# A change to a kernel

A Trainium2 kernel in raw Bass. Each change is traced through the code before it is run; then its result is given, and at the end why.

## The inputs

From the reference program:

~~~python
D_MODEL = 1024
BATCH = 1
SEQ = 512
DEPTH = 1
NSA_HEADS = 8
NSA_KV_GROUPS = 2
NSA_HEAD_DIM = 64
CMP_BLOCK = 32
CMP_STRIDE = 16
CMP_HIDDEN = 128
SEL_BLOCK = 64
SEL_TOPK = 8
WINDOW = 512
Q_BLOCK = 128
GLA_HEADS = 4
GLA_DK = 64
GLA_DV = 128
GLA_CHUNK = 64
GLA_LOWRANK = 16
GLA_TAU = 16.0
D_FF = 2816
EPS = 1e-6
NEG_INF = -1e30
FORCE = 1e9
NSA_Q_W = NSA_HEADS * NSA_HEAD_DIM
NSA_KV_W = NSA_KV_GROUPS * NSA_HEAD_DIM
GLA_K_W = GLA_HEADS * GLA_DK
GLA_V_W = GLA_HEADS * GLA_DV
D_MIX = NSA_Q_W + GLA_V_W
IN_SPLITS = (NSA_Q_W, NSA_KV_W, NSA_KV_W, NSA_KV_W, NSA_KV_W, NSA_KV_W, NSA_KV_W, NSA_HEADS * 3, GLA_K_W, GLA_K_W, GLA_V_W, GLA_V_W, GLA_LOWRANK)
D_IN_PROJ = sum(IN_SPLITS)
D_POOL = D_MODEL
POOL_GROUPS = 4
POOL_GROUP_DIM = D_POOL // POOL_GROUPS
POOL_WINDOWS = (2, 4, 8, 16)
D_MLSTM = D_MODEL
MLSTM_HEADS = 4
HEAD_DIM = D_MLSTM // MLSTM_HEADS
N_DIRS = 2
CONV_WIDTH = 5
CHUNK = 128
N_BRANCHES = 2
NEG_INIT = -1e30
_drawn_inputs = setup_inputs
def setup_inputs(seed=0):
    out = dict(first_inputs(seed))
    for name, value in second_inputs(seed + 1).items():
        if name != "x":
            out[name + "_2"] = value
    return out
def setup_inputs(seed=0):
    import zlib
    import numpy as np
    out = dict(_drawn_inputs(seed))
    spreads = {}
    factors = {'ffn1_norm': 3.915,
     'nsa_pe_k': 64.0,
     'nsa_pe_v': 32.961,
     'gla_norm': 21.793,
     'ffn2_norm': 5.996,
     'conv_qk_b_2': 8.0,
     'b_igate_2': 51.494,
     'nsa_w1_k': 5.354,
     'nsa_w2_k': 5.082}
    for name, (base, spread) in spreads.items():
        noise = np.random.default_rng([zlib.crc32(name.encode()), seed]).standard_normal(out[name].shape)
        drawn = base * np.exp(spread * noise) if base else spread * noise
        out[name] = __import__('jax').numpy.asarray(drawn.astype(out[name].dtype))
    for name, factor in factors.items():
        out[name] = (out[name] * factor).astype(out[name].dtype)
    return out
~~~

## The kernel

This version passes the check below. Parts that the changes do not touch are left out, as marked.

~~~python
from contextlib import ExitStack
import concourse.bass as bass
import numpy as np
from concourse import mybir
F32 = mybir.dt.float32
F32R = mybir.dt.float32r
I32 = mybir.dt.int32
ALU = mybir.AluOpType
ACT = mybir.ActivationFunctionType
AX = mybir.AxisListType
P = 128
T = 512
D = 1024
DC = D // P
TT = T // P
# ... lines 16 to 19 left out
NH, NG, DH = 8, 2, 64
HPG = NH // NG
CMP_BLOCK, CMP_STRIDE, CMP_HID = 32, 16, 128
NCMP = (T - CMP_BLOCK) // CMP_STRIDE + 1
NC32 = NCMP + 1
GH, GDK, GDV, GC = 4, 64, 128, 64
LOWR = 16
MH, MD, MC = 4, 256, 128
NCH = T // MC
VW = MD + 1
# ... lines 30 to 32 left out
MT_KC, MT_VC, MT_GATE, MT_GK, MT_GQ, MT_Q, MT_VS, MT_VW, MT_KS, MT_KW, MT_GR, MT_GV = (
    0, 1, 2, 3, 5, 7, 11, 12, 13, 14, 15, 19)
MTILES = 23
def kept(t):
    return t if t < MT_Q else t - HPG
RING = 3
# ... lines 39 to 42 left out
HALF_BANK, ADD_BANK = 5, 7
# ... lines 44 to 50 left out
U_PROJ = U_FFN1 + FFN_UNITS
U_MIXOUT = U_PROJ + MTILES
U_FFN2 = U_MIXOUT + DC
V_UNITS = DC // 2
U_VALUES = (U_FFN2 + FFN_UNITS, U_FFN2 + FFN_UNITS + V_UNITS + 1)
U_GATES = U_VALUES[0] + V_UNITS
HEAD_UNITS = 8
U_HEADS = U_VALUES[1] + V_UNITS
# ... lines 59 to 63 left out
U_OUT = U_PA + 2 * DC
NUNITS = U_OUT + DC
# ... lines 66 to 83 left out
class Chain:
    def __init__(self, engine, sem):
        self.engine, self.sem, self.n, self.offset = engine, sem, 0, 0
    def link(self, instruction):
        self.n += 1
        instruction.then_inc(self.sem, 1)
        self.engine.wait_ge(self.sem, self.n + self.offset)
# ... lines 91 to 95 left out
def build(nc, dram, out):
    with ExitStack() as ctx:
        def sb(name, shape, dt=F32, scope=ctx):
            return scope.enter_context(nc.sbuf_tensor(name, shape, dt))
        def sem(name):
            return ctx.enter_context(nc.semaphore(name))
        ps = ctx.enter_context(nc.psum_tensor("ps", [P, 8, T], F32))
        x = sb("x", [P, DC, T])
        h_hi = sb("h_hi", [P, DC, T], F32R)
        h_lo = sb("h_lo", [P, DC, T], F32R)
        w_raw = sb("w_raw", [P, 2, D])
        w_hi = sb("w_hi", [P, 2, D], F32R)
        w_lo = sb("w_lo", [P, 2, D], F32R)
# ... lines 109 to 124 left out
        ident, ones = c_("ident"), c_("ones")
# ... lines 126 to 137 left out
        mixer = ExitStack()
        own = ExitStack()
        queries = sb("queries", [P, HPG, T], F32, own)
        own.close()
        o_hi = sb("o_hi", [P, HPG, T], F32R, mixer)
        own = ExitStack()
# ... lines 144 to 146 left out
        own = ExitStack()
# ... lines 148 to 151 left out
        gel_four, pc_t = pc_t[:, NG, 0:NG * HPG * NC32].rearrange("p (g n) -> p g n", g=NG), pc_t[:, 0:NG, :]
        own = ExitStack()
        gtmp = sb("gtmp", [P, 8, T], F32, own)
        own.close()
        prob_t = sb("prob_t", [P, 4, T], F32, mixer)
        bias = sb("bias", [P, NG, T], F32, mixer)
        beyond = sb("beyond", [P, 2, T], F32, mixer)
        biases_of = [bias, beyond]
        proj = sb("proj", [P, MTILES - HPG, T], F32, mixer)
# ... lines 161 to 167 stand in the diff
        c_sum = sb("c_sum", [P, TT * NH], F32, mixer)
        nmax, psum_l = c_max[:, 0:4 * RING], c_sum[:, 0:4 * RING]
        decay = sb("decay", [P, 2, T], F32, mixer)
        gv_tok = sb("gv_tok", [P, TT, GH * GDV], F32, mixer)
        intra = sb("intra", [P, 2, 2, P], F32, mixer)
        state = sb("state", [P, 2, 2, GDV], F32, mixer)
        mixer.close()
# ... lines 175 to 193 left out
        edge = sb("edge", [64, 5, NCH], F32, heads)
        keep_bc = sb("keep_bc", [P, 2 * MH * NCH], F32, heads)
# ... lines 196 to 211 left out
        c_score = scr[:, 0:2, :].rearrange("p a t -> p (a t)").rearrange(
# ... lines 213 to 222 left out
        gated_v = proj[:, kept(MT_GR):kept(MT_GR) + GH, :]
# ... lines 224 to 258 left out
        go_turned, go_done, go_hi, go_lo = sem("go_turned"), sem("go_done"), sem("go_hi"), sem("go_lo")
        raw_full = [sem("raw_full0"), sem("raw_full1")]
        w_hi_done, w_lo_done = sem("w_hi_done"), sem("w_lo_done")
# ... lines 262 to 285 left out
        PER_J = len(BATCH_PARTS)
        NBATCH = HPG * PER_J
        def parts_of(n):
            at, found = 0, []
            for i, (b, qt) in enumerate(BATCH_PARTS[n % PER_J]):
                w = (qt + 1) * P
                found.append((i, b, qt, at, w))
# ... lines 293 to 297 left out
        def column(n, i, g):
            return 4 * (n % RING) + 2 * i + g
        HEADS_OF = [(h, h // 2, h % 2) for h in range(GH)]
# ... lines 301 to 307 stand in the diff
        kt_ready, kt_done = sem("kt_ready"), sem("kt_done")
        sel_done = sem("sel_done")
        sc_ready, nm_ready, dlog_done = sem("sc_ready"), sem("nm_ready"), sem("dlog_done")
# ... lines 311 to 338 left out
        def chunk_of(s, d):
            return s if d == 0 else NCH - 1 - s
        def stream(c):
            return hn_lo_done, c + 1
# ... lines 343 to 349 stand in the diff
            return ps[:, SQUARE_BANKS[c], :] if n == 0 and c in SQUARE_BANKS else scr[:, c, :]
        def head_bank(j, core):
            return j % 2 if core else OPENING_BANKS[j]
# ... lines 353 to 359 left out
        def unit(c, per=0, i=0):
            assert per % 2 == 0
            return c + per * i, c // 2 + per // 2 * i, c % 2
        @block.sync
        def _(sp):
# ... lines 365 to 367 left out
            def weights(u):
                sp.dma_start(w_raw[:, u, :], dram["units"][u]).then_inc(raw_full[u], 16)
# ... lines 370 to 375 left out
            for u in range(2, 4):
                sp.wait_ge(w_lo_done, u - 1)
                sp.dma_start(w_raw[:, u % 2, :], dram["units"][u]).then_inc(raw_full[u % 2], 16)
            sp.dma_start(const[:, FIRST_CONST:], dram["const"][:, FIRST_CONST:]).then_inc(rest_in, 16)
            with sp.Fori(2, (NUNITS + 1) // 2) as i:
                for slot in range(2):
                    sp.wait_ge(w_lo_done, 2 * i + slot - 1)
                    sp.dma_start(w_raw[:, slot, :],
                                 dram["units"][bass.ds(2 * i + slot, 1)].rearrange("u p n -> p (u n)")
                                 ).then_inc(raw_full[slot], 16)
# ... lines 386 to 393 left out
        def _(pool):
            def tail(u, slot):
                pool.wait_ge(w_hi_done, u + 1)
                nc.gpsimd.tensor_tensor(w_lo[:, slot, :], w_raw[:, slot, :], w_hi[:, slot, :].bitcast(F32),
                                        ALU.subtract).then_inc(w_lo_done, 1)
            def tails(first, end):
                if first % 2:
                    tail(first, 1)
                    first += 1
                with pool.Fori(first // 2, end // 2) as i:
                    for slot in range(2):
                        tail(2 * i + slot, slot)
                if end % 2:
                    tail(end - 1, 0)
            tail(0, 0)
            tail(1, 1)
            pool.wait_ge(w_hi_done, 3)
            nc.gpsimd.tensor_tensor(third_lo, w_raw[:, 0, :], third_hi.bitcast(F32), ALU.subtract).then_inc(w_lo_done, 1)
# ... lines 412 to 414 left out
            pool.wait_ge(gsq_done, GH * TT)
            nc.gpsimd.tensor_scalar(v, y, 1.0 / GDV, EPS, ALU.mult, ALU.add).then_inc(mean_sq, 1)
            pool.wait_ge(root_bits, 1)
            nc.gpsimd.tensor_scalar(y, y, 2.0 ** -65 / 1.48, None, ALU.mult).then_inc(root_step, 1)
            for n in range(3):
# ... lines 420 to 424 left out
                nc.gpsimd.tensor_scalar(t, t, -0.5, 1.5, ALU.mult, ALU.add).then_inc(root_step, 1)
# ... lines 426 to 428 left out
            for tt in range(TT):
                own = o_tok[:, tt, :].rearrange("p (h d) -> p h d", h=GH)
# ... lines 431 to 441 stand in the diff
        @block.tensor
        def _(pe):
            def tile_unit(un, bank, hi, lo, chunks=None, first=0, amid=None, amid_at=1, home=None):
                u, _, slot = un
                pe.wait_ge(w_lo_done, u + 1)
# ... lines 447 to 458 left out
            def first_pair():
# ... lines 460 to 471 left out
                for u in range(2):
                    pe.wait_ge(w_hi_done, u + 1)
# ... lines 474 to 478 left out
                pe.wait_ge(w_lo_done, 1)
# ... lines 480 to 487 left out
                pe.wait_ge(w_lo_done, 2)
# ... lines 489 to 512 left out
            def spread_columns(bank, columns):
                for q in range(TT):
                    mm = nc.tensor.matmul(ps[:, bank, q * P:(q + 1) * P], columns[:, q:q + 1].to_broadcast([P, P]),
                                          ident, start=True, stop=True)
# ... lines 517 to 530 left out
            def ffn(u0, n, norm_of):
# ... lines 532 to 552 left out
                def down(un, kp, half, start=False, stop=False):
                    u, _, slot = un
# ... lines 555 to 643 left out
            def turn_compressed_hidden():
                pe.wait_ge(gel_done, 2)
                nc.tensor.transpose(ps[:, 1, 0:P], gel_tok, ident).then_inc(cmp_pe, 1)
            def compressed_heads():
                pe.wait_ge(gate_done, 1)
                pe.wait_ge(gel_done, 3 + NG)
# ... lines 650 to 656 left out
            def turn_state_keys():
                for m in range(2):
                    pe.wait_ge(kst_done, m + 1)
                    for tt in range(TT):
                        at = slice(tt * P, (tt + 1) * P)
                        mm = nc.tensor.transpose(ps[:, m, at], gtmp[:, 4 * m, at], ident)
                    mm.then_inc(kst_turned, 1)
            def compressed_scores():
                pe.wait_ge(proj_done, 2 + MT_Q + HPG)
# ... lines 666 to 677 stand in the diff
                    pe.wait_ge(proj_done, 2 + t + 1)
                    for tt in range(TT):
                        at = slice(tt * P, (tt + 1) * P)
                        mm = nc.tensor.transpose(ps[:, 4 + b, at], tile_(t)[:, at], ident)
                    mm.then_inc(tok_ready, 1)
            def turn_compressed():
                pe.wait_ge(cprob_done, 1)
                pe.wait_ge(tok_done, 2)
                for g in range(NG):
# ... lines 687 to 706 left out
            def attention():
# ... lines 708 to 736 left out
                def linear_scores(tt):
                    tok = slice(tt * P, (tt + 1) * P)
                    if tt == 0:
                        pe.wait_ge(gv_copied, GH)
# ... lines 741 to 834 left out
            def head_values(half):
                for n in range(V_UNITS):
                    u, _, slot = unit(U_VALUES[half] + n)
                    pe.wait_ge(w_lo_done, u + 1)
                    for kk in range(2):
# ... lines 840 to 842 left out
                        for tt in range(TT):
# ... lines 844 to 851 left out
                            mm = nc.tensor.matmul(acc, h_hi[:, k, tok], w_lo[:, slot, at], start=False, stop=(k == DC - 1))
# ... lines 853 to 855 left out
            def turn_rows():
                pe.wait_ge(row_args, 1)
                pe.wait_ge(row_exp, 1)
                for n, (src, bank) in enumerate(((rows_of[3][0:64], 5), (rows_of[2][0:64], 6), (raw_f, 4))):
                    for c in range(NCH):
# ... lines 861 to 878 stand in the diff
                            pe.wait_ge(values_out, 2 * TT)
                        tile_unit(unit(U_HEADS + j, HEAD_UNITS, h), head_bank(j, core), n_hi, n_lo,
                                  stream if not core and j == 0 else None)
                    for i in () if units else GATE_B_AT[j]:
                        pe.wait_ge(ev_done, HEAD_UNITS * MH + i + 1)
# ... lines 884 to 931 left out
                def turn_outputs():
                    for c in range(NCH):
                        pe.wait_ge(hn_tok_done, NCH * p + c + 1)
# ... lines 935 to 963 left out
            def pooled():
# ... lines 965 to 981 left out
                for n in range(2):
                    u, _, slot = unit(U_MIX2 + n)
# ... lines 984 to 999 left out
            def output():
# ... lines 1001 to 1006 left out
                for k, tt, half, part in pieces:
                    u, _, slot = unit(U_OUT + k)
# ... lines 1009 to 1046 left out
        def _(act):
            def head(un):
                u, turn, slot = un
                act.wait_ge(raw_full[slot], 16 * (turn + 1))
                act.wait_ge(unit_done, u - 1)
                nc.scalar.activation(w_hi[:, slot, :], w_raw[:, slot, :], ACT.Copy).then_inc(w_hi_done, 1)
            def load_root():
                nc.scalar.activation(spare[:, :], c_("one"), ACT.Sqrt)
# ... lines 1055 to 1128 left out
            def project():
# ... lines 1130 to 1143 left out
                for u in range(MTILES):
# ... lines 1145 to 1161 left out
                    elif u == 9:
                        act.wait_ge(cmp_pe, 2)
                        nc.scalar.activation(gel[:, 0, 0:NG * NCMP], ps[:, 1, 0:NG * NCMP], ACT.Copy).then_inc(gel_done, 1)
                        for g in range(NG):
                            own = ps[:, 1, 64 + g * NCMP:64 + g * NCMP + NC32].unsqueeze(1).to_broadcast([P, HPG, NC32])
# ... lines 1167 to 1187 left out
            def duplicate():
                act.wait_ge(proj_done, 2 + 2)
                for s in range(2):
                    for g in range(NG):
                        for half in range(2):
                            act.dma_start(dup[half * DH:(half + 1) * DH, 2 * s + g, :],
                                          tile_(MT_KC + s)[g * DH:(g + 1) * DH]).then_inc(dup_in, 16)
# ... lines 1195 to 1213 left out
            def exponent(n):
                for i, b, qt, at, w in parts_of(n)[1]:
                    for g in range(NG):
                        own, col = prob[:, 2 * (n % RING) + g, at:at + w], column(n, i, g)
# ... lines 1218 to 1220 left out
            def attention():
# ... lines 1222 to 1230 left out
                def linear_squares(tt):
                    act.wait_ge(o_copied, tt + 1)
                    for k in range(GH):
                        at = slice(k * P, (k + 1) * P)
                        nc.scalar.activation(square_junk[:, at], o_tok[:, tt, at], ACT.Square,
                                             accum_out=g_col[:, tt * GH + k:tt * GH + k + 1]).then_inc(gsq_done, 1)
                def linear_head(h):
                    act.wait_ge(go_done, TT)
                    nc.scalar.activation(h_hi[:, 4 + h, :], gated_v[:, h, :], ACT.Copy).then_inc(go_hi, 1)
                for n in range(NBATCH):
                    if n == 0:
                        linear_values(2)
# ... lines 1243 to 1260 stand in the diff
                    if c < HPG:
                        raw_head(n, c, gain)
                    squares(n, c, c + 1)
                act.wait_ge(unit_done, u0 + DC)
                for c in range(HPG, DC):
                    raw_head(n, c, gain)
                head(unit(u0 + DC + 1))
# ... lines 1268 to 1305 left out
            def row_exponentials():
                act.wait_ge(edge_done, 1)
                nc.scalar.activation(edge[:, 4, :], edge[:, 4, :], ACT.Exp).then_inc(edge_exp, 1)
# ... lines 1309 to 1314 left out
            def mlstm(h, units=True, core=True):
                p = h - 1
                def take(j, dst, func):
                    act.wait_ge(unit_done, U_HEADS + HEAD_UNITS * h + j + 1)
                    if dst is None:
                        dst = merged[:, bass.ds(2 * h + j - 4, 1), :].rearrange("p a t -> p (a t)")
                    nc.scalar.activation(dst, ps[:, head_bank(j, core), :], func).then_inc(ev_done, 1)
# ... lines 1322 to 1329 left out
                def centre(j):
                    act.wait_ge(unit_done, U_HEADS + HEAD_UNITS * h + j + 1)
                    if core or j >= 2:
                        act.wait_ge(qk_done, 4 * h + j - 1)
                    at = (2 * h + j if j < 2 else 2 * h + DC + j - 2) * CONV + CONV // 2
# ... lines 1335 to 1341 stand in the diff
                        centre(j)
                        take(j, qk_pad[:, j % 2, CONV // 2:CONV // 2 + T], ACT.Copy)
                    elif j < 6:
# ... lines 1345 to 1358 left out
                def root():
                    act.wait_ge(hsq_done, NCH * p + NCH)
# ... lines 1361 to 1367 left out
                before = {1: [lambda: decays(0), lambda: decays(1)], 6: [squared, root], HEAD_UNITS: [y_head]}
                for j in range(HEAD_UNITS + 1):
                    for part in before.get(j, ()) if core else ():
                        part()
# ... lines 1372 to 1377 stand in the diff
                        scale_x(2 * j - 5)
                    for i in () if units else GATE_B_AT_ACT[j]:
                        head(unit(U_GB + i + 2))
                        act.wait_ge(unit_done, U_GB + i + 1)
                        if i == 6:
                            act.wait_ge(y_done, Y_FREE + 2 * MH)
                        nc.scalar.activation(merged[:, i, :], ps[:, i % 2, :], ACT.Sigmoid,
                                             bias=p_("b_merge", DC + i, DC + i + 1)).then_inc(ev_done, 1)
# ... lines 1386 to 1401 left out
            def pooled():
# ... lines 1403 to 1407 left out
                for j in range(DC):
# ... lines 1409 to 1414 left out
                    nc.scalar.activation(u_pad[:, j % 2, 8:8 + T], ps[:, 2 + j % 2, :], ACT.Copy).then_inc(ev_done, 1)
# ... lines 1416 to 1418 left out
                    for tt in range(TT):
                        at = slice(tt * P, (tt + 1) * P)
                        ins = nc.scalar.activation(x[:, j, at], ps[:, 4 + j % 4, at], ACT.Copy, scale=x_col[:, tt:tt + 1])
                    ins.then_inc(xt_done, 1)
                for j in range(DC):
                    head(unit(U_POOL + DC + j + 2))
                    act.wait_ge(unit_done, U_POOL + DC + j + 1)
                    nc.scalar.activation(silu_z[:, j, :], ps[:, 2 + j % 2, :], ACT.Silu).then_inc(ev_done, 1)
# ... lines 1427 to 1429 left out
                for n in range(2):
                    head(unit(U_MIX2 + n + 2))
                    for c in range(4 * n, 4 * n + 4):
                        act.wait_ge(y_done, Y_FREE + 2 * MH + c + 1)
# ... lines 1434 to 1456 left out
            link = Chain(act, act_chain).link
# ... lines 1458 to 1495 left out
        def _(dve):
            chain = Chain(dve, dve_chain)
# ... lines 1498 to 1501 left out
            def add_square(n, c):
# ... lines 1503 to 1508 left out
                ins = nc.vector.tensor_tensor(scr[:, 0, :], scr[:, 0, :], square_of(n, c), ALU.add)
                if c < DC - 1:
                    chain.link(ins)
                else:
                    ins.then_inc(sqsum_done, 1)
# ... lines 1514 to 1525 left out
            def ffn(u0, n, norm_of, gain):
# ... lines 1527 to 1529 left out
                with dve.Fori(0, FT // 2) as i:
                    chain.enter(i, 2)
                    for f in range(2):
                        dve.wait_ge(unit_done, u0 + 4 * i + 2 * f + 1)
                        nc.vector.tensor_tensor(silu[:, f, :], ps[:, 4 + 2 * f, :], r_row[:, :], ALU.mult
                                                ).then_inc(scaled_done, 1)
                        dve.wait_ge(unit_done, u0 + 4 * i + 2 * f + 2)
# ... lines 1537 to 1542 left out
                        nc.vector.tensor_tensor(hid_lo[:, at, :].rearrange("p a t -> p (a t)"), hid[:, f, :],
                                                hid_hi[:, at, :].rearrange("p a t -> p (a t)").bitcast(F32),
                                                ALU.subtract).then_inc(hid_lo_done, 1)
                    chain.leave(FT // 2)
                for half in range(2):
                    for d in range(4 * half, 4 * half + 4):
                        if d % 4 < 3:
                            dve.wait_ge(down_done, 6 * n + 3 * half + d % 4 + 1)
                        else:
                            dve.wait_ge(unit_done, u0 + 2 * FT + (half + 1) * (FT // 2))
                        nc.vector.scalar_tensor_tensor(x[:, d, :], ps[:, d, :], 0.5, x[:, d, :],
                                                       ALU.mult, ALU.add).then_inc(x_done, 1)
# ... lines 1555 to 1560 left out
            def take(first, end):
                for u in range(first, end):
                    dve.wait_ge(unit_done, U_PROJ + u + 1)
                    if MT_GQ <= u < MT_Q + HPG:
                        dst = queries[:, u - MT_Q, :] if u >= MT_Q else tile_(u)
                        ins = nc.vector.scalar_tensor_tensor(dst, ps[:, project_bank(u), :], DH ** -0.5, r_row[:, :],
                                                             ALU.mult, ALU.mult)
                    else:
                        ins = nc.vector.tensor_tensor(tile_(u), ps[:, project_bank(u), :], r_row[:, :], ALU.mult)
                    ins.then_inc(proj_done, 1)
# ... lines 1571 to 1577 stand in the diff
                take(0, 5)
                dve.wait_ge(dup_in, 8 * 16)
                for s in range(2):
                    for half in range(2):
                        r = slice(half * DH, (half + 1) * DH)
                        for part in range(2):
                            tok = dup[r, 2 * s:2 * s + 2, :].rearrange("p g (n c) -> p c g n", c=16)
                            src = tok[:, half:16:2, :, part:part + NCMP]
                            pos = p_("pe", s * 16 + part * 8, s * 16 + part * 8 + 8)[r].unsqueeze(2).unsqueeze(3)
                            ins = nc.vector.tensor_tensor(rows[r, s, part * 8:part * 8 + 8, :, :], src,
                                                          pos.to_broadcast([DH, 8, NG, NCMP]), ALU.add)
                    ins.then_inc(rows_done, 1)
                    take(5 + s, 6 + s)
                for m in range(2):
# ... lines 1592 to 1594 left out
                    nc.vector.tensor_tensor_scan(s[3], c_("keep"), s[2], 0.0, ALU.mult, ALU.add).then_inc(b_done, 1)
# ... lines 1596 to 1604 left out
                for m in range(2):
# ... lines 1606 to 1608 left out
                    nc.vector.tensor_tensor(s[0], k_in[:, m, :], s[2], ALU.mult).then_inc(kst_done, 1)
                    dve.wait_ge(eb_done, 2 * m + 2)
                    nc.vector.tensor_tensor(k_in[:, m, :], k_in[:, m, :], s[1], ALU.mult)
# ... lines 1612 to 1618 stand in the diff
                for m in range(2):
                    dve.wait_ge(kst_turned, m + 1)
                    nc.vector.tensor_copy(kst_tok[:, :, m * P:(m + 1) * P],
                                          ps[:, m, :].rearrange("p (q d) -> p q d", q=TT)).then_inc(kst_copied, 1)
                take(12, 13)
# ... lines 1624 to 1633 stand in the diff
                    return v.unsqueeze(2).to_broadcast([P, TT * NH, NC32])
                chain.link(nc.vector.tensor_reduce(c_max[:, :], sc3, AX.X, ALU.max))
                nc.vector.tensor_tensor(sc3, sc3, rep_(c_max[:, :]), ALU.subtract).then_inc(cexp_ready, 1)
# ... lines 1637 to 1658 left out
            def biases(j):
                if j >= 2:
                    dve.wait_ge(neg_done, 2 * parts_before(PER_J * (j - 1)))
                for g in range(NG):
                    h = j + HPG * g
                    ins = nc.vector.tensor_scalar(biases_of[j % 2][:, g, :], c_("dist"), c_("slope")[:, h:h + 1], None,
                                                  ALU.mult)
                ins.then_inc(bias_done, 1)
# ... lines 1667 to 1680 left out
            def attention():
                def finish(n):
# ... lines 1683 to 1687 left out
                    for i, b, qt, at, w in parts:
                        for g in range(NG):
                            h, col = j + HPG * g, column(n, i, g)
                            own = prob[:, 2 * (n % RING) + g, at:at + w]
# ... lines 1692 to 1694 left out
                def tail_of(j):
                    dve.wait_ge(o_hi_done, j + 1)
                    nc.vector.tensor_tensor(o_lo[:, j, :], ps[:, PV_BANK, :], o_hi[:, j, :].bitcast(F32),
                                            ALU.subtract).then_inc(o_lo_done, 1)
# ... lines 1699 to 1705 left out
                def linear_state(n):
# ... lines 1707 to 1711 left out
                    for m in range(2):
                        at = n % 2 * 2 * GDV + m * GDV
                        new, add = state[:, m, (n + 1) % 2, :], ps[:, ADD_BANK, at:at + GDV]
                        if n == 0:
                            ins = nc.vector.tensor_copy(new, add)
                        else:
                            end = n * GC + GC - 1
                            ins = nc.vector.scalar_tensor_tensor(new, state[:, m, n % 2, :], decay[:, m, end:end + 1], add,
                                                                 ALU.mult, ALU.add)
                    ins.then_inc(state_done, 1)
# ... lines 1722 to 1725 left out
                def linear_out(tt):
                    dve.wait_ge(go_turned, tt + 1)
                    dve.wait_ge(gr_done, GH)
# ... lines 1729 to 1734 stand in the diff
                        if step == 0:
                            linear_mask(tt)
                        elif step == 1:
# ... lines 1738 to 1749 left out
                for n in range(NBATCH):
# ... lines 1751 to 1754 left out
                        tail_of(n // PER_J - 1)
                    if n + 2 < NBATCH:
                        negative(n + 2)
# ... lines 1758 to 1763 stand in the diff
                    dve.wait_ge(unit_done, u0 + c + 1)
                    nc.vector.tensor_tensor(x[:, c, :], ps[:, 2 + c % 2, :], x[:, c, :], ALU.add).then_inc(x_done, 1)
                    if c < HPG:
                        raw_tail(n, c, gain)
                    if 1 <= c < DC - 1:
# ... lines 1769 to 1774 stand in the diff
                    dve.wait_ge(hn_lo_done, c - 1)
                nc.vector.scalar_tensor_tensor(ps[:, STREAM_BANKS[c % 2], :], x[:, c, :], g_both[:, c:c + 1], ps[:, 6, :],
                                               ALU.mult, ALU.mult).then_inc(hn_done, 1)
            def stream_rest(c):
                dve.wait_ge(hn_hi_done, c + 1)
                nc.vector.tensor_tensor(n_lo[:, c, :], ps[:, STREAM_BANKS[c % 2], :], n_hi[:, c, :].bitcast(F32), ALU.subtract
# ... lines 1781 to 1811 left out
            def row_ends():
# ... lines 1813 to 1824 left out
                nc.vector.tensor_tensor(kp, mb, ma, ALU.subtract).then_inc(edge_done, 1)
                def chunks(v, r):
                    return v[r].rearrange("p (c t) -> p c t", c=NCH)
                def spread(v, r):
                    return (v[r, ::-1] if r is bwd else v[r]).unsqueeze(2).to_broadcast([32, NCH, MC])
                for r in (fwd, bwd):
                    ins = nc.vector.tensor_tensor(chunks(raw_m, r), chunks(cm, r), spread(mb, r), ALU.max)
                chain.link(ins)
                for r in (fwd, bwd):
                    nc.vector.tensor_tensor(chunks(raw_i, r), spread(mb, r), chunks(raw_m, r), ALU.subtract)
                    nc.vector.tensor_tensor(chunks(rows_of[2], r), chunks(a, r), spread(ma, r), ALU.subtract)
# ... lines 1836 to 1841 stand in the diff
                    nc.vector.tensor_tensor(row[64:P, :], raw, row[0:64, :].bitcast(F32), ALU.subtract)
                for n, (dst, bank) in enumerate(((a_tok, 5), (wk_tok, 6), (floor_tok, 4))):
                    dve.wait_ge(tokrow_ready, n + 1)
                    nc.vector.tensor_copy(dst[:, :, :].rearrange("p c r -> p (c r)"), ps[:, bank, 0:NCH * 64])
                dve.wait_ge(tokrow_ready, 4)
                nc.vector.tensor_copy(keep_bc[:, :], ps[:, 7, 0:2 * MH * NCH]).then_inc(tokrow_done, 1)
                dve.wait_ge(tokrow_done, 1)
            def mlstm(h, units=True, core=True):
                p = h - 1
                def convolve(j):
                    dve.wait_ge(ev_done, HEAD_UNITS * h + j + 3)
                    acc = scr[:, 2 + j % 2, :]
                    at = (2 * h + j if j < 2 else 2 * h + DC + j - 2) * CONV
                    for k in (0, 1, 3, 4):
                        tap, w = qk_pad[:, j % 2, k:k + T], p_("conv_w")[:, bass.ds(at + k, 1)]
                        ins = nc.vector.scalar_tensor_tensor(acc, tap, w, acc, ALU.mult, ALU.add)
                        if k < CONV - 1:
                            chain.link(ins)
                    ins.then_inc(conv_done, 1)
                def gate_product(e):
                    dve.wait_ge(ev_done, HEAD_UNITS * h + 6 + e + 3)
# ... lines 1863 to 1871 left out
                def keys():
                    for d in range(2):
                        ins = nc.vector.tensor_tensor(sel[:, d, :], ident[:, bass.ds(p + 32 * d, 1)].to_broadcast([P, P]),
                                                      ident[:, bass.ds(p + 32 * d + 64, 1)].to_broadcast([P, P]), ALU.add)
                    ins.then_inc(sel_done, 1)
                    for e in range(2):
                        dve.wait_ge(kt_ready, 2 * p + e + 1)
                        nc.vector.tensor_copy(k_tok[:, :, e * P:(e + 1) * P],
                                              ps[:, 2 + e, :].rearrange("p (c d) -> p c d", c=NCH)).then_inc(kt_done, 1)
# ... lines 1881 to 1883 left out
                def decays(d):
                    dve.wait_ge(nm_ready, 2 * p + d + 1)
                    for c in range(NCH):
                        at = slice(c * MC, (c + 1) * MC)
                        ins = nc.vector.scalar_tensor_tensor(d_mat[:, d, at], ps[:, NM_BANKS[d], at], a_tok[:, c, bass.ds(p + 32 * d, 1)],
                                                             c_(("upper", "lower")[d]), ALU.add, ALU.add)
                    ins.then_inc(dlog_done, 1)
                    dve.wait_ge(in_ready, 2 * p + d + 1)
                    for e in range(2):
                        ins = nc.vector.scalar_tensor_tensor(q_sc[:, d, e, :], qk[:, e, :], MD ** -0.5, ps[:, IN_BANKS[d], :],
                                                             ALU.mult, ALU.mult)
                    ins.then_inc(qs_done, 1)
# ... lines 1896 to 1901 left out
                def step(n):
                    s, d = STEPS[n]
                    c = chunk_of(s, d)
                    if s < NCH - 1:
# ... lines 1906 to 1909 left out
                        for e in range(2):
                            new, add = c_state[:, d, e, :], ps[:, add_bank(n) + e, 0:VW]
                            if s == 0:
                                ins = nc.vector.tensor_copy(new, add)
                            else:
                                at = bass.ds(p * NCH + d * MH * NCH + s, 1)
                                ins = nc.vector.scalar_tensor_tensor(new, new, keep_bc[:, at], add, ALU.mult, ALU.add)
                        ins.then_inc(c_done, 1)
# ... lines 1918 to 1942 left out
                def y_tail():
                    for e in range(2):
                        dve.wait_ge(y_hi_done, 2 * p + e + 1)
                        at = bass.ds(2 * p + e, 1)
                        nc.vector.tensor_tensor(y_lo[:, at, :].rearrange("p a t -> p (a t)"), yb[:, e, :],
                                                y_hi[:, at, :].rearrange("p a t -> p (a t)").bitcast(F32), ALU.subtract
# ... lines 1949 to 1951 left out
                        part(*arg)
                if not core:
                    gates()
# ... lines 1955 to 1960 stand in the diff
                    return
                run(core, (keys,), (decays, 0), (decays, 1), (weigh_scores,))
                run(units, (convolve, 0))
                run(core, (step, 0), (step, 1))
                run(units, (convolve, 1))
                run(core, (step, 2), (step, 3))
                run(units, (convolve, 2))
                run(core, (step, 4), (step, 5))
# ... lines 1969 to 1972 left out
            def merge_b():
                dve.wait_ge(ev_done, HEAD_UNITS * MH + DC + 2)
# ... lines 1975 to 1979 left out
            def merge_a():
                with dve.Fori(0, DC // 2) as i:
                    chain.enter(i, 2)
                    for j in range(2):
# ... lines 1984 to 1988 left out
                        nc.vector.tensor_tensor(m, m, gate[:, j, :], ALU.add).then_inc(mg_done, 1)
                        dve.wait_ge(m_hi_done, 2 * i + j + 1)
                        nc.vector.tensor_tensor(m_lo[:, at, :], merged[:, at, :], m_hi[:, at, :].bitcast(F32),
                                                ALU.subtract).then_inc(m_lo_done, 1)
                    chain.leave(DC // 2)
            def pooled():
# ... lines 1995 to 2001 left out
                for c in range(DC):
                    g = c // 2
                    w = POOL_W[g]
                    dve.wait_ge(ev_done, EV_POOL + 2 + c + 1)
# ... lines 2006 to 2014 left out
                    nc.vector.tensor_tensor(scr[:, c, :], scr[:, c, :], u[:, 8:8 + T], ALU.subtract).then_inc(pool_done, 1)
# ... lines 2016 to 2018 left out
                for n in range(2):
                    dve.wait_ge(unit_done, U_MIX2 + n + 1)
                    dve.wait_ge(ev_done, EV_POOL + 2 + 2 * DC)
# ... lines 2022 to 2078 left out
        at, width = CONSTS[name]
# ... lines 2080 to 2153 left out
        at, width = PARAMS[name]
# ... lines 2155 to 2192 left out
~~~

## The check

Each version is built for the chip and then run in the instruction-level simulator with its race detector on. The run must end, and the outputs must be finite and agree with the reference within bounds. A version can fail by a data race, a semaphore race, a deadlock, NaN or inf, wrong values, a read of memory that it has not written, or a refusal by the build. The simulator fills memory that was never written with NaN and refuses most reads of bytes that still belong to an earlier tile. The race detector takes semaphore waits and drains, with what follows from them, as order. Queue order serves between TensorE's matmuls and transposes, except in the row-tile case below; on another engine it does not order a compute instruction's write after an earlier compute instruction's read, whatever the distance. It also counts as data races, when nothing orders them, two engines on one PSUM bank and 32-partition quadrant, reads included; two matmuls from different row tiles of one tiling mode into one bank and quadrant; and two Pool instructions in which different Q7 cores both read or both write the same 16 partitions, the cores being counted from each operand's start partition. A wait on an engine's compute instruction covers its earlier compute instructions. Most reads of SBUF or PSUM bytes last written under another tensor's name are refused, padding included.

## Change 1, to the kernel above

~~~diff
--- before.py
+++ after.py
@@ -161,7 +161,8 @@
         v_tok = sb("v_tok", [P, TT, 2, NG * DH], F32, mixer)
         gate_tok = sb("gate_tok", [P, TT, 3 * NH], F32, mixer)
         gel = sb("gel", [P, 2, NG * NC32], F32, mixer)
-        kc_t = sb("kc_t", [P, NC32], F32, mixer)
+        sb("spare_columns", [P, NC32], F32, mixer)
+        kc_both = gel[:, 1, :]
         vc_tok = sb("vc_tok", [P, NG, DH], F32, mixer)
         gel_tok = vc_tok[:, :, :].rearrange("p g d -> p (g d)")
         c_max = sb("c_max", [P, TT * NH], F32, mixer)
@@ -301,7 +302,7 @@
         x_out, x_out_pool = sem("x_out"), sem("x_out_pool")
         rows_in, row_l = sem("rows_in"), sem("row_l")
         row_args, row_exp = sem("row_args"), sem("row_exp")
-        edge_done, edge_exp = sem("edge_done"), sem("edge_exp")
+        edge_done, edge_exp, edge_laid = sem("edge_done"), sem("edge_exp"), sem("edge_laid")
         tokrow_ready, tokrow_done = sem("tokrow_ready"), sem("tokrow_done")
         ev_done = sem("ev_done")
         conv_done, qk_done = sem("conv_done"), sem("qk_done")
@@ -343,7 +344,7 @@
         def raw(n):
             return lambda c: (raw_lo_done, DC * n + c + 1)
         STREAM_BANKS = (5, 7)
-        OPENING_BANKS = (4, 6, 0, 1, 0, 1, 0, 1)
+        OPENING_BANKS = (4, 6, 0, 1, 2, 3, 0, 1)
         NM_BANKS, IN_BANKS = (7, 3), (4, 5)
         SQUARE_BANKS = {1: 1, 2: 2, 3: 3, 4: 7, 5: 0}
         def square_of(n, c):
@@ -431,11 +432,9 @@
                 pool.wait_ge(o_copied, tt + 1)
                 nc.gpsimd.tensor_tensor(own, own, g_col[:, tt * GH:(tt + 1) * GH].unsqueeze(2).to_broadcast([P, GH, GDV]), ALU.mult
                                         ).then_inc(go_scaled, 1)
-            for h in range(GH):
-                pool.wait_ge(go_hi, h + 1)
-                nc.gpsimd.tensor_tensor(h_lo[:, 4 + h, :], gated_v[:, h, :], h_hi[:, 4 + h, :].bitcast(F32), ALU.subtract
-                                        ).then_inc(go_lo, 1)
-            tails(U_MIXOUT + 2, NUNITS)
+            tails(U_MIXOUT + 2, U_FFN2 + 1)
+            pool.wait_ge(w_lo_done, U_FFN2 + 2)
+            tails(U_FFN2 + 2, NUNITS)
             for n in POOL_ADDS:
                 pool.wait_ge(sum_done, n + 1)
                 nc.gpsimd.tensor_tensor(sum_piece(n), sum_piece(n), x_piece(n), ALU.add).then_inc(x_out_pool, 1)
@@ -666,12 +665,10 @@
                 pe.wait_ge(gln_done, 2)
                 pe.wait_ge(kvc_done, 1)
                 for qt in range(TT):
-                    for h in range(NH):
-                        g, j = h // HPG, h % HPG
-                        r = slice(g * DH, (g + 1) * DH)
-                        at = (qt * HPG + j) * 32
-                        mm = nc.tensor.matmul(ps[:, 6 + g, at:at + NC32], queries[r, j, qt * P:(qt + 1) * P],
-                                              kc_t[r, :], start=True, stop=True)
+                    for j in range(HPG):
+                        at = (qt % 2 * HPG + j) * NG * NC32
+                        mm = nc.tensor.matmul(ps[:, 6 + qt // 2, at:at + NG * NC32], queries[:, j, qt * P:(qt + 1) * P],
+                                              kc_both, start=True, stop=True)
                 mm.then_inc(cmp_pe, 1)
             def turn_values():
                 for b, t in enumerate((MT_VS, MT_VW)):
@@ -861,18 +858,14 @@
                         mm = nc.tensor.transpose(ps[:, bank, c * 64:(c + 1) * 64], src[:, c * MC:(c + 1) * MC],
                                                  ident[0:64, 0:64])
                     mm.then_inc(tokrow_ready, 1)
-                pe.wait_ge(edge_exp, 1)
-                for d in range(2):
-                    for h in range(MH):
-                        r, at = 32 * d + h, (d * MH + h) * NCH
-                        mm = nc.tensor.matmul(ps[:, 7, at:at + NCH], ident[0:64, r:r + 1].to_broadcast([64, P]),
-                                              edge[:, 4, :], start=True, stop=True)
-                mm.then_inc(tokrow_ready, 1)
+                pe.wait_ge(edge_laid, 1)
+                nc.tensor.matmul(ps[:, 7, 0:2 * MH * NCH], ones[0:64, :], keep_bc[0:64, :], start=True, stop=True
+                                 ).then_inc(tokrow_ready, 1)
             def mlstm(h, units=True, core=True):
                 p = h - 1
                 def project(j):
                     if units:
-                        pe.wait_ge(ev_done, HEAD_UNITS * h + j + 1)
+                        pe.wait_ge(ev_done, HEAD_UNITS * h + (j + 1 if core or j < 4 else 4 if j < 6 else j - 1))
                         if not core and j == 0:
                             pe.wait_ge(gates_out, 1)
                         elif not core and j == 2:
@@ -1243,18 +1236,18 @@
                         linear_values(3)
                     if n + 2 < NBATCH:
                         exponent(n + 2)
+                    if n == NBATCH - 1:
+                        linear_head(0)
+                        linear_head(1)
                     copy(n)
                     if n % PER_J == 1 and n > 1:
                         head_of(n // PER_J - 1)
                     if n and n % LIN_SLOTS == 0 and n <= TT * LIN_SLOTS:
                         linear_squares(n // LIN_SLOTS - 1)
-                    if n == NBATCH - 1:
-                        linear_head(0)
-                        linear_head(1)
-                load_root()
                 for h in range(2, GH):
                     linear_head(h)
                 head_of(HPG - 1)
+                load_root()
             def to_stream(u0, n, gain):
                 for c in range(DC - 1):
                     head(unit(u0 + c + 2))
@@ -1335,7 +1328,8 @@
                     nc.scalar.activation(scr[:, 2 + j % 2, :], ps[:, head_bank(j, core), :], ACT.Copy,
                                          scale=p_("conv_w")[:, bass.ds(at, 1)])
                 def project(j):
-                    head(unit(U_HEADS + j + 2, HEAD_UNITS, h))
+                    if core or j != 3:
+                        head(unit(U_HEADS + j + 2, HEAD_UNITS, h))
                     if j < 4:
                         if j >= 2:
                             activate(j - 2)
@@ -1372,6 +1366,7 @@
                     if units and j < HEAD_UNITS:
                         project(j)
                     if not core and j == 2:
+                        head(unit(U_HEADS + 5))
                         row_exponentials()
                     if not core and 3 <= j < 7:
                         scale_x(2 * j - 6)
@@ -1571,7 +1566,6 @@
             def beside_projections():
                 nc.vector.memset(intra[:, :, :, :], 0.0)
                 nc.vector.memset(gel_tok, 0.0)
-                nc.vector.memset(kc_t[:, NCMP:], 0.0)
                 inverse(1)
                 dve.wait_ge(r_row_done, 2)
                 dve.wait_ge(rest_in, 16)
@@ -1612,7 +1606,10 @@
                     nc.vector.tensor_tensor(q_in[:, m, :], q_in[:, m, :], decay[:, m, :], ALU.mult)
                 take(10, 11)
                 dve.wait_ge(cmp_pe, 3)
-                nc.vector.tensor_copy(kc_t[:, 0:NCMP], ps[:, 4, 0:NCMP])
+                chain.link(nc.vector.memset(kc_both, 0.0))
+                for g in range(NG):
+                    r = slice(g * DH, (g + 1) * DH)
+                    nc.vector.tensor_copy(kc_both[r, g * NC32:g * NC32 + NCMP], ps[r, 4, 0:NCMP])
                 nc.vector.tensor_copy(vc_tok[:, :, :].rearrange("p g d -> p (g d)"), ps[:, 5, 0:NG * DH]
                                       ).then_inc(kvc_done, 1)
                 take(11, 12)
@@ -1624,10 +1621,11 @@
                 dve.wait_ge(cmp_pe, 4)
                 dve.wait_ge(w1_in, 32)
                 cb = cbias[:, :].rearrange("p (q h n) -> p q h n", q=TT, h=NH)
-                for g in range(NG):
-                    hs = slice(g * HPG, (g + 1) * HPG)
-                    psc = ps[:, 6 + g, :].rearrange("p (q h n) -> p q h n", q=TT, h=HPG)
-                    ins = nc.vector.tensor_tensor(c_score[:, :, hs, :], psc, cb[:, :, hs, :], ALU.add)
+                for b in range(2):
+                    psc = ps[:, 6 + b, :].rearrange("p (q h g n) -> p q h g n", q=2, h=HPG, g=NG)
+                    for g in range(NG):
+                        qs, hs = slice(2 * b, 2 * b + 2), slice(g * HPG, (g + 1) * HPG)
+                        ins = nc.vector.tensor_tensor(c_score[:, qs, hs, :], psc[:, :, :, g, :], cb[:, qs, hs, :], ALU.add)
                 chain.link(ins)
                 sc3 = c_score.rearrange("p q h n -> p (q h) n")
                 def rep_(v):
@@ -1729,6 +1727,10 @@
                     own = gated_v[:, :, tt * P:(tt + 1) * P]
                     nc.vector.scalar_tensor_tensor(own, ps[:, GO_BANKS[tt], :].rearrange("p (h t) -> p h t", h=GH), p_("g_gla"), own,
                                                    ALU.mult, ALU.mult).then_inc(go_done, 1)
+                def linear_tail(h):
+                    dve.wait_ge(go_hi, h + 1)
+                    nc.vector.tensor_tensor(h_lo[:, 4 + h, :], gated_v[:, h, :], h_hi[:, 4 + h, :].bitcast(F32), ALU.subtract
+                                            ).then_inc(go_lo, 1)
                 def linear(n):
                     tt, step = (n - 1) // LIN_SLOTS, (n - 1) % LIN_SLOTS
                     if 1 <= n <= TT * LIN_SLOTS:
@@ -1758,6 +1760,8 @@
                     if n % PER_J == 1 and n // PER_J < HPG - 1:
                         biases(n // PER_J + 1)
                     linear(n)
+                for h in range(GH):
+                    linear_tail(h)
                 tail_of(HPG - 1)
             def to_stream(u0, n, gain):
                 for c in range(DC):
@@ -1769,6 +1773,10 @@
                         add_square(n, c)
                 for c in range(HPG, DC):
                     raw_tail(n, c, gain)
+                u, _, slot = unit(u0 + DC + 1)
+                dve.wait_ge(w_hi_done, u + 1)
+                nc.vector.tensor_tensor(w_lo[:, slot, :], w_raw[:, slot, :], w_hi[:, slot, :].bitcast(F32), ALU.subtract
+                                        ).then_inc(w_lo_done, 1)
                 add_square(n, DC - 1)
             def stream_part(c):
                 if c >= 2:
@@ -1836,6 +1844,12 @@
                 chain.link(nc.vector.tensor_tensor(raw_f, b[0:64], raw_m, ALU.add))
                 nc.vector.tensor_scalar(raw_f, raw_f, -1.0, 88.0, ALU.mult, ALU.min)
                 nc.vector.tensor_scalar(raw_m, raw_m, -1.0, None, ALU.mult).then_inc(row_args, 1)
+            def lay_edges():
+                dve.wait_ge(edge_exp, 1)
+                own = ident[0:64, 0:64].rearrange("p (d r) -> p d r", d=2)[:, :, 0:MH].unsqueeze(3).to_broadcast([64, 2, MH, NCH])
+                nc.vector.tensor_tensor(keep_bc[0:64, :].rearrange("p (d h c) -> p d h c", d=2, h=MH), own,
+                                        edge[:, 4, :].unsqueeze(1).unsqueeze(1).to_broadcast([64, 2, MH, NCH]), ALU.mult
+                                        ).then_inc(edge_laid, 1)
             def row_columns():
                 dve.wait_ge(row_exp, 1)
                 for row, raw in ((row_m, raw_m), (row_i, raw_i)):
@@ -1955,6 +1969,8 @@
                     row_ends()
                     for j in range(4):
                         convolve(j)
+                        if j == 2:
+                            lay_edges()
                     row_columns()
                     gate_product(0)
                     gate_product(1)
~~~

### Trace

1. Hunks in order.
 - 161: `kc_t` becomes an unused `spare_columns` of equal size; `kc_both = gel[:, 1, :]`, [128, 64].
 - 301: adds semaphore `edge_laid`.
 - 343: `OPENING_BANKS` entries 4 and 5 become banks 2 and 3.
 - 431: Pool loses the four `go_lo` subtractions; `tails` is split around unit U_FFN2+1.
 - 666: compressed scores use K=128 against `kc_both`, in banks 6 and 7.
 - 861: eight keep matmuls become one on `ones` and `keep_bc`; PE waits on `edge_laid`; `project` gets new `ev_done` thresholds.
 - 1243: ACT runs `linear_head(0)` and `(1)` before `copy(n)`; `load_root` goes last.
 - 1335, 1372: the head of unit U_HEADS+5 moves ahead of `row_exponentials`.
 - 1571, 1612, 1624: memset removed, block-diagonal `kc_both` built, `c_score` read in the new layout.
 - 1729, 1758: DVE gains `linear_tail`.
 - 1769: DVE computes `w_lo` of unit u0+DC+1.
 - 1836, 1955: DVE gains `lay_edges`.

2. Is `kc_both` fully written, and free? NCMP=31 and NC32=32. `chain.link(nc.vector.memset(kc_both, 0.0))` covers all 64 columns and waits, so the later copies to rows 0:64, columns 0:31 and rows 64:128, columns 32:63 are ordered after it. The printed ACT write goes to `gel[:, 0, 0:NG * NCMP]`, the other half. Other uses of `gel` stand in omitted lines. PE reads after `pe.wait_ge(kvc_done, 1)`, raised by the later DVE copy to `vc_tok`, which covers these copies.

3. Do the scores land where they are read? For qt=0, j=0 the columns are 0:64 of bank 6; for qt=1, j=3, (4+3)*64=448, so 448:512 of bank 6; qt=3 ends at 512 of bank 7. Rows of group 0 multiply zeros in columns 32:64, so each 32-column piece holds one group. The read `"p (q h g n)"` with 2·4·2·32=512 is the same layout, and [128,2,4,32] matches `c_score[:, qs, hs, :]`. The values agree with the old per-group products. Each matmul starts its own disjoint columns, so none accumulates on another.

4. Opening banks. `convolve(j)` waits for `ev_done` 8h+j+3 after `take(j)`, so two increments precede head 0. For j=6, bank 0 last held j=2, whose take gives 5; the new wait is j-1=5. For j=7, 6 is needed and waited. For j=4 and 5 the banks are 2 and 3; PE passed `pe.wait_ge(values_out, 2 * TT)` at j=2. The bank choice of `head_values` is in omitted lines. In head 1, `ps[:, 2 + e, :]` receives key transposes; the waits before them are omitted, so whether ACT's take of bank 3 precedes them cannot be settled. No finding rests on it.

5. Head order on ACT: j=2 gives unit 4, then `head(unit(U_HEADS + 5))`, then j=3 skips, and j=4 gives 6. Unit 5's head waits for `unit_done` U_HEADS+4, meaning unit 3 finished. Unit 3 needs `ev_done` 4 (take 1) and the head issued at j=1, both earlier. A cycle would need `turn_rows` ahead of unit 3 on PE; that call is omitted.

6. `lay_edges` computes `keep_bc[p, d, h, c] = ident[p, 32d+h] * edge[p, 4, c]` over 64 rows. Multiplying by ones sums p, leaving edge[32d+h, 4, c], the old result; the old matmul also summed zero times the other rows, so no new NaN arises. DVE waits `edge_exp`; PE waits `edge_laid`; the final copy into `keep_bc` waits `tokrow_ready` 4, after PE's read. DVE itself reaches `lay_edges` after `convolve(2)`, whose `ev_done` 5 needs take(2), already issued before `row_exponentials`. The width of `ones` is not printed.

7. `linear_tail` has only SBUF operands and waits `go_hi` h+1, so DVE may do it. `go_lo` now has increments from DVE alone. On ACT, `linear_head(0)` waits `go_done` 4 before the last `copy(n)`. A cycle is possible only if the turning on PE follows that copy, and the PE lines are omitted. `linear_squares(3)` is issued at n=4·LIN_SLOTS, while NBATCH-1 is 4·PER_J-1, not a multiple of 4, so it comes in an earlier trip. Nothing printed closes a cycle.

8. The split of `w_lo_done`. Pool runs `tails(U_MIXOUT + 2, U_FFN2 + 1)`, whose last trip is unit U_FFN2, raising the count from U_FFN2 to U_FFN2+1. Since U_FFN2 = U_MIXOUT+DC, DVE's `unit(u0 + DC + 1)` for u0=U_MIXOUT is U_FFN2+1, the unit Pool skips. Pool then waits for U_FFN2+2, so the totals and later counts agree.

9. Is DVE's increment ordered after Pool's increment for U_FFN2? DVE's only new wait in this hunk is `dve.wait_ge(w_hi_done, u + 1)`, value U_FFN2+2, an ACT event. ACT's `head` for U_FFN2+1 waits for `raw_full[slot]` and `unit_done` at U_FFN2, that is, unit U_FFN2-1 finished. PE's unit U_FFN2-1 waited for `w_lo_done` U_FFN2 only.

10. The DMA route is the other candidate. The load of u waits for `w_lo_done` at `2 * i + slot - 1`, which is u-1. For u=U_FFN2+1 this is U_FFN2, covering Pool's tail of U_FFN2-1 and nothing later. DVE's earlier waits, `unit_done` up to u0+DC, reach the same point. Pool's tail of U_FFN2 needs only `w_hi_done` U_FFN2+1 and runs by itself. No printed wait puts it before DVE's increment.

11. Follow the consequence. With `w_lo_done` at U_FFN2, either Pool's or DVE's increment can bring U_FFN2+1. PE's wait for unit U_FFN2, value u+1=U_FFN2+1, can be met by DVE's while Pool is still writing that slot of `w_lo`. The load of unit U_FFN2+2 waits for the same value and could overwrite the `w_raw` slot that Pool reads. The Trainium skill's architecture overview says that engines run in parallel with their own streams and meet only through semaphores, so the usual timing is no order. Previously all increments came from Pool, whose single stream made the count name one unit.

12. The DVE write itself is otherwise sound: its slot last served U_FFN2-1, which PE finished before DVE's `unit_done` wait, and both operands lie in SBUF.

13. Weighing: the new score layout, bank thresholds and edge matmul close on printed lines; a few placements are unseen. Two unordered increments of `w_lo_done` by different engines, meeting one wait, exist on every schedule as a missing edge. The forecast is a semaphore race at `w_lo_done` U_FFN2+1, with the data races on `w_lo` and `w_raw` as its consequence.

Verdict before the run: it fails with a semaphore race (chance of passing: 14 in 100).

### Result

The version failed with a semaphore race.

~~~text
SemaphoreRace: DVE (I-7441) increments semaphore 158:w_lo_done from 98 to 99 and is not ordered after SP (I-8767)'s wait for it >= 98, which can be met by Pool (I-187) (incremented it to 98) and also by this update: on hardware the wait may pass after either.
~~~

## Trying a fix

Steps 8 to 11 found it. The message's 98 is `U_FFN2 + 1`: Pool's tail of unit `U_FFN2` raises `w_lo_done` to 98, and DVE's update to 99 for the next unit has no order after that or SP's wait. DVE must first wait for 98, the value `u`.

~~~diff
--- before.py
+++ after.py
@@ -1775,4 +1775,5 @@
                     raw_tail(n, c, gain)
                 u, _, slot = unit(u0 + DC + 1)
+                dve.wait_ge(w_lo_done, u)
                 dve.wait_ge(w_hi_done, u + 1)
                 nc.vector.tensor_tensor(w_lo[:, slot, :], w_raw[:, slot, :], w_hi[:, slot, :].bitcast(F32), ALU.subtract
~~~

DVE's increment now follows the Pool increments counted by any wait for 98, so it can no longer stand in for one. Pool already waits for 99 before its next tail, so both handovers are ordered. Pool's tail of `U_FFN2` needs only an ACT head issued before the one DVE awaits, so no cycle appears. The total is unchanged. What remains is a fault hidden in the unprinted bank users, `turn_rows` placement or width of `ones`. Chance of passing: 80 in 100.

The patched version passed the check.

The patched version passed, though it was not run on a chip. The pass confirms that `dve.wait_ge(w_lo_done, u)` cures the fault and closes no cycle. Its price is one overlap: DVE's subtraction for unit `U_FFN2 + 1` can no longer begin before Pool's tail of `U_FFN2` is done. Every hunk of the change stays, though no run tested one alone. The forecast's doubts on bank users, `turn_rows` and `ones` were guesses at left-out lines. The printed lines show no other place to mend.

## Why change 1 failed

The rule: an increment that a `>=` wait did not count is safe when it is ordered after that wait, or after the increments that the wait counted. The added wait supplies the second order. In the kernel before the change, all printed `w_lo_done` increments came from Pool's one stream, which kept the count in step with the units.

A chip is exposed too: the Trainium skill's architecture overview says engines meet only through semaphores. Actual corruption there is not run.

The trace in hindsight. The forecast was right, by the true cause, and steps 8 to 10 decided it. Step 11 named both affected waits; the message names SP's, while PE's has the same value in code but is not in the message. Steps 4, 5 and 7 left doubts on omitted lines (key transposes in bank 3, the `turn_rows` call, the turning on PE), and step 6 the width of `ones`; the patched version keeps those edits and passed, so under the check they are settled. The data races on `w_lo` and `w_raw` that step 13 expected as a consequence were not reported by the failing run, and the patched version shows none.

To carry over. When one unit of a counted stream moves to another engine, check that the new engine's increment is ordered after the increments that each earlier wait counts, or after that wait itself. A wait for the previous count gives the first order, and other waits may give either one. A later wait by the old engine orders only the other side.
